# First raw-Bass version of the whole block: retention, RG-LRU, output projection with LayerNorm, and PEER expert lookup, hand-synchronised over five engines

A Trainium2 kernel in raw Bass, reviewed for correctness before it was run.

## The reference

~~~python
import math
import jax, jax.numpy as jnp
from jax import lax
import numpy as np
D_MODEL = 2048
BATCH = 1
SEQ = 512
DEPTH = 1
CHUNK = 64
MIX_WIDTH = D_MODEL
RET_WIDTH = MIX_WIDTH // 2
LRU_WIDTH = MIX_WIDTH - RET_WIDTH
RET_HEADS = 8
RET_HEAD_DIM = RET_WIDTH // RET_HEADS
LRU_BLOCKS = 8
LRU_BLOCK_DIM = LRU_WIDTH // LRU_BLOCKS
CONV_WIDTH = 4
LRU_C = 8.0
ROPE_BASE = 10000.0
PEER_HEADS = 8
PEER_QUERY_DIM = 256
PEER_HALF = PEER_QUERY_DIM // 2
N_KEYS = 128
N_EXPERTS = N_KEYS * N_KEYS
PEER_TOPK = 16
PEER_TOKEN_BLOCK = 128
IN_COLS = 4 * RET_WIDTH + 2 * LRU_WIDTH
DN_ALPHA = (2.0 * DEPTH) ** 0.25
DN_BETA = (8.0 * DEPTH) ** -0.25
LN_EPS = 1e-5
GN_EPS = 1e-6
kernel_name = "hybrid_retention_rglru_peer_deepnorm"
def layer_norm(x, g, b):
    x32 = x.astype(jnp.float32)
    mu = jnp.mean(x32, axis=-1, keepdims=True)
    var = jnp.mean(jnp.square(x32 - mu), axis=-1, keepdims=True)
    return (x32 - mu) * lax.rsqrt(var + LN_EPS) * g + b
def rotary(x, positions):
    half = x.shape[-1] // 2
    inv_freq = ROPE_BASE ** (-jnp.arange(half, dtype=jnp.float32) / half)
    ang = positions.astype(jnp.float32)[..., None] * inv_freq
    cos = jnp.cos(ang)[:, :, None, :]
    sin = jnp.sin(ang)[:, :, None, :]
    x1, x2 = x[..., :half], x[..., half:]
    return jnp.concatenate([x1 * cos - x2 * sin, x2 * cos + x1 * sin], axis=-1)
def retention(q, k, v, g, positions):
    B, S = q.shape[:2]
    NC = S // CHUNK
    H, dh = RET_HEADS, RET_HEAD_DIM
    q = rotary(q.reshape(B, S, H, dh).astype(jnp.float32), positions) * (dh ** -0.5)
    k = rotary(k.reshape(B, S, H, dh).astype(jnp.float32), positions)
    v = v.reshape(B, S, H, dh).astype(jnp.float32)
    gamma = 1.0 - 2.0 ** (-5.0 - jnp.arange(H, dtype=jnp.float32))
    log_g = jnp.log(gamma)
    l = jnp.arange(CHUNK, dtype=jnp.float32)
    d_intra = jnp.exp(log_g[:, None, None] * jnp.abs(l[:, None] - l[None, :]))
    q_dec = jnp.exp(log_g[None, :] * (l[:, None] + 1.0))
    k_dec = jnp.exp(log_g[None, :] * (CHUNK - 1.0 - l[:, None]))
    chunk_dec = jnp.exp(log_g * CHUNK)
    qc = q.reshape(B, NC, CHUNK, H, dh)
    kc = k.reshape(B, NC, CHUNK, H, dh)
    vc = v.reshape(B, NC, CHUNK, H, dh)
    scores = jnp.einsum('bncht,bnmht->bnhcm', qc, kc) * d_intra
    o_intra = jnp.einsum('bnhcm,bnmhe->bnche', scores, vc)
    kv = jnp.einsum('bnmht,bnmhe->bnhte', kc * k_dec[:, :, None], vc)
    def step(state, kv_n):
        return chunk_dec[:, None, None] * state + kv_n, state
    _, states = lax.scan(step, jnp.zeros((B, H, dh, dh), jnp.float32), jnp.moveaxis(kv, 1, 0))
    states = jnp.moveaxis(states, 0, 1)
    o_cross = jnp.einsum('bncht,bnhte->bnche', qc * q_dec[:, :, None], states)
    o = (o_intra + o_cross).reshape(B, S, H, dh)
    mu = jnp.mean(o, axis=-1, keepdims=True)
    var = jnp.mean(jnp.square(o - mu), axis=-1, keepdims=True)
    o = ((o - mu) * lax.rsqrt(var + GN_EPS)).reshape(B, S, RET_WIDTH)
    return jax.nn.silu(g.astype(jnp.float32)) * o
def rglru(xr, gr, conv_w, conv_b, w_ra, b_ra, w_ri, b_ri, lam):
    B, S = xr.shape[:2]
    x = xr.astype(jnp.float32)
    pad = jnp.pad(x, ((0, 0), (CONV_WIDTH - 1, 0), (0, 0)))
    xc = conv_b + sum(conv_w[kk] * pad[:, kk:kk + S] for kk in range(CONV_WIDTH))
    xh = xc.reshape(B, S, LRU_BLOCKS, LRU_BLOCK_DIM)
    r = jax.nn.sigmoid(jnp.einsum('bsgi,gij->bsgj', xh, w_ra).reshape(B, S, LRU_WIDTH) + b_ra)
    i = jax.nn.sigmoid(jnp.einsum('bsgi,gij->bsgj', xh, w_ri).reshape(B, S, LRU_WIDTH) + b_ri)
    log_a = LRU_C * r * jax.nn.log_sigmoid(lam.astype(jnp.float32))
    a = jnp.exp(log_a)
    b = jnp.sqrt(-jnp.expm1(2.0 * log_a)) * (i * xc)
    def combine(e1, e2):
        a1, b1 = e1
        a2, b2 = e2
        return a1 * a2, a2 * b1 + b2
    _, h = lax.associative_scan(combine, (a, b), axis=1)
    return h * jax.nn.gelu(gr.astype(jnp.float32))
def peer(x, w_pq, sub_keys, peer_u, peer_v):
    B, S, D = x.shape
    xt = x.reshape(-1, PEER_TOKEN_BLOCK, D)
    K = PEER_TOPK
    def block(xb):
        q = (xb @ w_pq).reshape(PEER_TOKEN_BLOCK, PEER_HEADS, 2, PEER_HALF)
        s1 = jnp.einsum('thd,hnd->thn', q[:, :, 0], sub_keys[:, 0])
        s2 = jnp.einsum('thd,hnd->thn', q[:, :, 1], sub_keys[:, 1])
        v1, i1 = lax.top_k(s1, K)
        v2, i2 = lax.top_k(s2, K)
        cand = (v1[..., :, None] + v2[..., None, :]).reshape(PEER_TOKEN_BLOCK, PEER_HEADS, K * K)
        vs, ci = lax.top_k(cand, K)
        e1 = jnp.take_along_axis(i1, ci // K, axis=-1)
        e2 = jnp.take_along_axis(i2, ci % K, axis=-1)
        expert = e1 * N_KEYS + e2
        gates = jax.nn.softmax(vs.astype(jnp.float32), axis=-1)
        u = peer_u[expert]
        act = jax.nn.gelu(jnp.einsum('thkd,td->thk', u, xb))
        return jnp.einsum('thk,thkd->td', gates * act, peer_v[expert])
    return lax.map(block, xt).reshape(B, S, D)
def setup_inputs(seed: int = 0) -> dict:
    key = jax.random.key(seed)
    ks = jax.random.split(key, 18)
    f32 = jnp.float32
    x = jax.random.normal(ks[0], (BATCH, SEQ, D_MODEL), f32)
    positions = jnp.broadcast_to(jnp.arange(SEQ, dtype=jnp.int32), (BATCH, SEQ))
    col_scale = jnp.concatenate([
        jnp.ones((2 * RET_WIDTH,), f32), jnp.full((RET_WIDTH,), DN_BETA, f32),
        jnp.ones((RET_WIDTH,), f32), jnp.full((LRU_WIDTH,), DN_BETA, f32),
        jnp.ones((LRU_WIDTH,), f32)])
    w_in = jax.random.normal(ks[1], (DEPTH, D_MODEL, IN_COLS), f32) * (D_MODEL ** -0.5) * col_scale
    w_out = jax.random.normal(ks[2], (DEPTH, MIX_WIDTH, D_MODEL), f32) * (MIX_WIDTH ** -0.5) * DN_BETA
    conv_w = jax.random.normal(ks[3], (DEPTH, CONV_WIDTH, LRU_WIDTH), f32) * (CONV_WIDTH ** -0.5)
    conv_b = 0.01 * jax.random.normal(ks[4], (DEPTH, LRU_WIDTH), f32)
    w_ra = jax.random.normal(ks[5], (DEPTH, LRU_BLOCKS, LRU_BLOCK_DIM, LRU_BLOCK_DIM), f32) * (LRU_BLOCK_DIM ** -0.5)
    b_ra = 0.01 * jax.random.normal(ks[6], (DEPTH, LRU_WIDTH), f32)
    w_ri = jax.random.normal(ks[7], (DEPTH, LRU_BLOCKS, LRU_BLOCK_DIM, LRU_BLOCK_DIM), f32) * (LRU_BLOCK_DIM ** -0.5)
    b_ri = 0.01 * jax.random.normal(ks[8], (DEPTH, LRU_WIDTH), f32)
    a_c = jax.random.uniform(ks[9], (DEPTH, LRU_WIDTH), f32, minval=0.9, maxval=0.999)
    a0 = a_c ** (1.0 / LRU_C)
    lru_lambda = jnp.log(a0) - jnp.log1p(-a0)
    ln1_g = 1.0 + 0.02 * jax.random.normal(ks[10], (DEPTH, D_MODEL), f32)
    ln1_b = 0.02 * jax.random.normal(ks[11], (DEPTH, D_MODEL), f32)
    w_pq = jax.random.normal(ks[12], (DEPTH, D_MODEL, PEER_HEADS * PEER_QUERY_DIM), f32) * (D_MODEL ** -0.5)
    sub_keys = jax.random.normal(ks[13], (DEPTH, PEER_HEADS, 2, N_KEYS, PEER_HALF), f32) * (PEER_HALF ** -0.5)
    peer_u = jax.random.normal(ks[14], (DEPTH, N_EXPERTS, D_MODEL), f32) * (D_MODEL ** -0.5)
    peer_v = jax.random.normal(ks[15], (DEPTH, N_EXPERTS, D_MODEL), f32) * DN_BETA
    ln2_g = 1.0 + 0.02 * jax.random.normal(ks[16], (DEPTH, D_MODEL), f32)
    ln2_b = 0.02 * jax.random.normal(ks[17], (DEPTH, D_MODEL), f32)
    return {"x": x, "positions": positions, "w_in": w_in, "w_out": w_out,
            "conv_w": conv_w, "conv_b": conv_b, "w_ra": w_ra, "b_ra": b_ra,
            "w_ri": w_ri, "b_ri": b_ri, "lru_lambda": lru_lambda,
            "ln1_g": ln1_g, "ln1_b": ln1_b, "w_pq": w_pq, "sub_keys": sub_keys,
            "peer_u": peer_u, "peer_v": peer_v, "ln2_g": ln2_g, "ln2_b": ln2_b}
def reference(x, positions, w_in, w_out, conv_w, conv_b, w_ra, b_ra, w_ri, b_ri, lru_lambda,
              ln1_g, ln1_b, w_pq, sub_keys, peer_u, peer_v, ln2_g, ln2_b):
    R, L = RET_WIDTH, LRU_WIDTH
    h = x
    for l in range(DEPTH):
        proj = h @ w_in[l]
        q, k, v, g, xr, gr = jnp.split(proj, [R, 2 * R, 3 * R, 4 * R, 4 * R + L], axis=-1)
        y_ret = retention(q, k, v, g, positions)
        y_lru = rglru(xr, gr, conv_w[l], conv_b[l], w_ra[l], b_ra[l], w_ri[l], b_ri[l], lru_lambda[l])
        mix = jnp.concatenate([y_ret, y_lru], axis=-1) @ w_out[l]
        h = layer_norm(DN_ALPHA * h + mix, ln1_g[l], ln1_b[l])
        h = layer_norm(DN_ALPHA * h + peer(h, w_pq[l], sub_keys[l], peer_u[l], peer_v[l]), ln2_g[l], ln2_b[l])
    return h
_drawn_inputs = setup_inputs
def setup_inputs(seed=0):
    import zlib
    import numpy as np
    out = dict(_drawn_inputs(seed))
    spreads = {}
    factors = {'b_ra': 44.572, 'b_ri': 35.468, 'ln2_g': 8.439, 'ln2_b': 8.211}
    for name, (base, spread) in spreads.items():
        noise = np.random.default_rng([zlib.crc32(name.encode()), seed]).standard_normal(out[name].shape)
        drawn = base * np.exp(spread * noise) if base else spread * noise
        out[name] = __import__('jax').numpy.asarray(drawn.astype(out[name].dtype))
    for name, factor in factors.items():
        out[name] = (out[name] * factor).astype(out[name].dtype)
    return out
~~~

## The kernel

A first version; none has passed the check yet.

The kernel computes the whole layer in fp32 in one launch. Eighty weight units stream through four SBUF slots into the projections, and retention is recast as one decay-masked product per head. The RG-LRU uses a tanh identity and a hardware scan. PEER picks experts on the Vector engine, gathers their rows through an eight-slot ring, and accumulates on the tensor engine with diagonal matrices. Engines overlap by head or group parity, and every hand-off is a counting semaphore.

~~~python
from contextlib import ExitStack
import concourse.bass as bass
from concourse import mybir
F32 = mybir.dt.float32
I32 = mybir.dt.int32
U32 = mybir.dt.uint32
ALU = mybir.AluOpType
ACT = mybir.ActivationFunctionType
AX = mybir.AxisListType
P = 128
SEQ = 512
D = 2048
TT = SEQ // P
KT = D // P
HEADS = 8
CHUNK = 64
K = 16
NKEYS = 128
NW = 4
BANK = 512
COLS = 512
NG = 8
ALPHA = 2.0 ** 0.25
LN_EPS = 1e-5
GN_EPS = 1e-6
LRU_C = 8.0
NEG = -3.0e38
ROUND = 1.5 * 2.0 ** 23
U_VG, U_LRU, U_QK, U_OUT, U_PQ, U_END = 0, 16, 32, 48, 64, 80
def two_pi_parts():
    import math
    parts, rest = [], 2 * math.pi
    for n in range(4):
        step = 2.0 ** (-9 - 12 * n)
        part = float(int(rest / step)) * step if n < 3 else rest
        parts.append(part)
        rest -= part
    return parts
def build(nc, x_tok, x_t, positions, w_units, gate_w, chan, sub_t, ln1_t, ln_rows, peer_u, peer_v,
          ident_c, decay_c, freq_c, iota_c, out):
    ctx = ExitStack()
    with ctx:
        def sb(name, shape, dt=F32):
            return ctx.enter_context(nc.sbuf_tensor(name, shape, dt))
        def sem(name):
            return ctx.enter_context(nc.semaphore(name))
        big = sb("big", [P, KT * SEQ + 2 * NKEYS])
        vg = sb("vg", [P, TT, D])
        ring = sb("ring", [P, NG, D])
        h_tok = sb("h_tok", [P, TT, D])
        rows = sb("rows", [P, 2, D])
        work = sb("work", [P, 10 * BANK])
        mid = sb("mid", [P, 4 * BANK])
        ident = sb("ident", [P, P])
        iota = sb("iota", [P, K])
        chan_sb = sb("chan_sb", [P, 8, HEADS])
        c8 = sb("c8", [P, HEADS])
        small = sb("small", [P, 128])
        topk = sb("topk", [P, 200])
        gates = sb("gates", [P, 2, K])
        eidx = sb("eidx", [P, 2, K], U32)
        freq = sb("freq", [P, 1])
        ln1_col = sb("ln1_col", [P, 2, KT])
        xT = big[:, 0:KT * SEQ].rearrange("p (k t) -> p k t", k=KT)
        keys = big[:, :].rearrange("p (g n) -> p g n", n=2 * NKEYS)
        keys_by_unit = big[:, 0:KT * SEQ].rearrange("p (t m n) -> p t m n", t=TT, n=NKEYS)
        hT = vg[:, :, :].rearrange("p t d -> p (t d)").rearrange("p (k t) -> p k t", k=KT)
        mixT = ring[:, 0:4, :].rearrange("p s d -> p (s d)").rearrange("p (k t) -> p k t", k=KT)
        wslot = [ring[:, NG - NW + s, :] for s in range(NW)]
        decay = rows[:, :, :].rearrange("p a d -> p (a d)").rearrange("p (h t) -> p h t", h=HEADS)
        w = [work[:, n * BANK:(n + 1) * BANK] for n in range(10)]
        cosT, sinT = mid[:, 0:BANK], mid[:, BANK:2 * BANK]
        sub_sb = mid[:, :].rearrange("p (n k) -> p n k", k=NKEYS)
        wgate = mid[:, 2 * BANK:3 * BANK].rearrange("p (b a n) -> p b a n", b=2, a=2)
        xc = [w[0], w[1]]
        rgate, igate, a_t, th, gelu_gr, den, s_in, hscan = w[2], w[3], w[4], w[5], w[6], w[7], w[8], w[9]
        qT, kT, rot = [w[0], w[1]], [w[2], w[3]], [w[4], w[5]]
        probs = work[:, 6 * BANK:10 * BANK].rearrange("p (i t) -> p i t", i=TT)
        normed = mid[:, 2 * BANK:3 * BANK].rearrange("p (c e) -> p c e", c=TT)
        qpT = [w[0], w[1]]
        diag = work[:, 0:4 * BANK].rearrange("p (j t) -> p j t", j=K)
        y_out = work[:, 4 * BANK:8 * BANK]
        s_cp, s_low = work[:, 4096:4352], work[:, 4352:4480]
        cand, cand_low = work[:, 4480:4736], work[:, 4736:4992]
        pick = mid[:, 0:256].rearrange("p (k j) -> p k j", j=K)
        pick2 = mid[:, 256:512].rearrange("p (k j) -> p k j", j=K)
        alpha_id = mid[:, 512:640]
        act_u = mid[:, 640:656]
        act_g = mid[:, 656:672]
        wgt = mid[:, 672:688]
        v1, v2 = topk[:, 0:16], topk[:, 16:32]
        i1, i2, ci = topk[:, 32:48].bitcast(U32), topk[:, 48:64].bitcast(U32), topk[:, 64:80].bitcast(U32)
        i1f, i2f = topk[:, 80:96], topk[:, 96:112]
        vs = topk[:, 112:128]
        c1, c2 = topk[:, 128:144].bitcast(U32), topk[:, 144:160].bitcast(U32)
        cf, e1 = topk[:, 160:176], topk[:, 176:192]
        ssum, rsum = topk[:, 192:193], topk[:, 193:194]
        stats = small[:, 0:96].rearrange("p (t c s) -> p t c s", t=TT, c=4)
        mv = small[:, 96:104].rearrange("p (t s) -> p t s", t=TT)
        sd, rstd = small[:, 104:108], small[:, 108:112]
        lam = [small[:, 8 * n:8 * n + 8] for n in range(8)]
        ang, turns, hi_turns, prod = w[2], w[3], w[4], w[5]
        pos_i = work[:, 3072:3584].bitcast(I32)
        psum = ctx.enter_context(nc.psum_tensor("psum", [P, 8, BANK], F32))
        def bank(n):
            return psum[:, n, :]
        x_landed = [sem(f"x_landed{n}") for n in range(4)]
        w_landed = [sem(f"w_landed{n}") for n in range(NW)]
        consts_landed = sem("consts_landed")
        decay_landed = sem("decay_landed")
        tok_landed = sem("tok_landed")
        gate_landed = [sem("gate_landed0"), sem("gate_landed1")]
        rows_landed = sem("rows_landed")
        rows2_landed = sem("rows2_landed")
        sub_landed = sem("sub_landed")
        units_done = sem("units_done")
        vg_bank_done = sem("vg_bank_done")
        vg_bank_free = sem("vg_bank_free")
        lam_ready = sem("lam_ready")
        c8_ready = sem("c8_ready")
        trig_ready = sem("trig_ready")
        sin_done = sem("sin_done")
        conv_done = sem("conv_done")
        gates_mm = sem("gates_mm")
        lru_act = sem("lru_act")
        sq_ready = sem("sq_ready")
        sq_done = sem("sq_done")
        lru_done = sem("lru_done")
        rot_q = sem("rot_q")
        rot_k = sem("rot_k")
        scores_mm = sem("scores_mm")
        masked = sem("masked")
        o_mm = sem("o_mm")
        var_ready = sem("var_ready")
        sd_ready = sem("sd_ready")
        ret_done = sem("ret_done")
        ret_tr = sem("ret_tr")
        ret_copied = sem("ret_copied")
        mix_bank_done = sem("mix_bank_done")
        mix_added = sem("mix_added")
        ln1_normed = sem("ln1_normed")
        h_tr = sem("h_tr")
        h_copied = sem("h_copied")
        h_ready = sem("h_ready")
        qp_copied = sem("qp_copied")
        key_mm = sem("key_mm")
        keys_copied = sem("keys_copied")
        picked = sem("picked")
        exp_in = sem("exp_in")
        exp_out = sem("exp_out")
        g_landed = [sem(f"g_landed{n}") for n in range(NG)]
        u_used = sem("u_used")
        v_used = sem("v_used")
        gelu_out = sem("gelu_out")
        diag_ready = sem("diag_ready")
        acc_read = sem("acc_read")
        y_ready = sem("y_ready")
        y_stored = sem("y_stored")
        y_free = sem("y_free")
        out_v = out.rearrange("b (t p) d -> (b t) p d", p=P)
        block = ctx.enter_context(nc.Block())
        @block.sync
        def _(sp):
            for s in range(NW):
                sp.dma_start(xT[:, 4 * s:4 * s + 4, :], x_t[s]).then_inc(x_landed[s], 16)
                sp.dma_start(wslot[s], w_units[s]).then_inc(w_landed[s], 16)
            with sp.Fori(1, U_END // NW) as r:
                for s in range(NW):
                    sp.wait_ge(units_done, NW * r + s + 1 - NW)
                    sp.dma_start(wslot[s], w_units[NW * r + s]).then_inc(w_landed[s], 16)
            sp.sem_inc(y_free, 1)
            with sp.Fori(0, TT) as t:
                sp.wait_ge(y_ready, t + 1)
                sp.dma_start(out_v[t], y_out).then_inc(y_stored, 16)
                sp.wait_ge(y_stored, 16 * (t + 1))
                sp.sem_inc(y_free, 1)
        @block.scalar
        def _(act):
            act.dma_start(chan_sb[:, :, :], chan).then_inc(consts_landed, 16)
            act.dma_start(freq[:, :], freq_c).then_inc(consts_landed, 16)
            act.dma_start(pos_i, positions.partition_broadcast(P)).then_inc(consts_landed, 16)
            act.dma_start(ident[:, :], ident_c).then_inc(consts_landed, 16)
            act.dma_start(iota[:, :], iota_c).then_inc(consts_landed, 16)
            act.dma_start(ln1_col[:, :, :], ln1_t).then_inc(consts_landed, 16)
            act.dma_start(decay, decay_c).then_inc(decay_landed, 16)
            act.dma_start(h_tok[:, :, :], x_tok).then_inc(tok_landed, 16)
            act.wait_ge(lam_ready, 1)
            act.activation(lam[2], lam[1], ACT.Exp, scale=-1.0).then_inc(lam_ready, 1)
            act.wait_ge(trig_ready, 1)
            act.activation(sinT, sinT, ACT.Sin).then_inc(sin_done, 1)
            act.activation(cosT, cosT, ACT.Sin).then_inc(sin_done, 1)
            act.sem_inc(vg_bank_free, TT)
            for g in range(4):
                for t in range(TT):
                    act.wait_ge(vg_bank_done, TT * g + t + 1)
                    act.activation(vg[:, t, g * COLS:(g + 1) * COLS], bank(t),
                                   ACT.Copy if g < 2 else ACT.Silu).then_inc(vg_bank_free, 1)
            def lru(g, p):
                act.wait_ge(gates_mm, g + 1)
                if not isinstance(g, int) or g >= 1:
                    act.wait_ge(lru_done, g)
                act.activation(rgate, bank(4 * p + 2), ACT.Sigmoid, bias=chan_sb[:, 5, bass.ds(g, 1)])
                act.activation(igate, bank(4 * p + 3), ACT.Sigmoid, bias=chan_sb[:, 6, bass.ds(g, 1)])
                act.drain()
                act.activation(a_t, rgate, ACT.Exp, scale=c8[:, bass.ds(g, 1)])
                act.activation(th, rgate, ACT.Tanh, scale=c8[:, bass.ds(g, 1)]).then_inc(lru_act, 1)
                act.wait_ge(units_done, U_LRU + 2 * g + 2)
                act.activation(gelu_gr, bank(4 * p + 1), ACT.Gelu_apprx_tanh).then_inc(lru_act, 1)
                act.wait_ge(sq_ready, g + 1)
                act.activation(s_in, s_in, ACT.Sqrt).then_inc(sq_done, 1)
            act.wait_ge(c8_ready, 1)
            lru(0, 0)
            lru(1, 1)
            with act.Fori(1, HEADS // 2) as r:
                for p in range(2):
                    lru(2 * r + p, p)
            with act.Fori(0, HEADS) as h:
                act.wait_ge(var_ready, h + 1)
                act.activation(sd, sd, ACT.Sqrt).then_inc(sd_ready, 1)
            act.wait_ge(var_ready, HEADS + 1)
            act.activation(sd, sd, ACT.Sqrt).then_inc(sd_ready, 1)
            act.wait_ge(masked, TT * HEADS)
            act.dma_start(rows[:, :, :], ln_rows[0:2].partition_broadcast(P)).then_inc(rows_landed, 16)
            act.wait_ge(ret_done, HEADS)
            act.dma_start(sub_sb, sub_t).then_inc(sub_landed, 16)
            for k in range(KT):
                act.wait_ge(h_tr, k + 1)
                act.activation(hT[:, k, :], bank(k % 8), ACT.Identity, bias=ln1_col[:, 1, k:k + 1],
                               scale=ln1_col[:, 0, k:k + 1]).then_inc(h_copied, 1)
            def peer_q(n, p):
                act.wait_ge(units_done, U_PQ + n + 1)
                if not isinstance(n, int) or n >= 2:
                    act.wait_ge(key_mm, n - 1)
                act.activation(qpT[p], bank(p), ACT.Copy).then_inc(qp_copied, 1)
            def peer_s(n, p):
                act.wait_ge(key_mm, n + 1)
                act.activation(keys_by_unit[:, :, bass.ds(n, 1), :].rearrange("p t a n -> p t (a n)"),
                               bank(2 + p).rearrange("p (t n) -> p t n", t=TT),
                               ACT.Copy).then_inc(keys_copied, 1)
            for n in range(4):
                peer_q(n, n % 2)
                if n:
                    peer_s(n - 1, (n - 1) % 2)
            with act.Fori(1, 4) as r:
                for m in range(4):
                    peer_q(4 * r + m, m % 2)
                    peer_s(4 * r + m - 1, (m - 1) % 2)
            peer_s(15, 1)
            act.wait_ge(h_ready, 1)
            act.dma_start(rows[:, :, :], ln_rows[2:4].partition_broadcast(P)).then_inc(rows2_landed, 16)
            def softmax(g):
                act.wait_ge(exp_in, g + 1)
                act.activation(e1, cf, ACT.Exp, accum_out=ssum).then_inc(exp_out, 1)
            softmax(0)
            with act.Fori(0, TT) as t:
                with act.Fori(0, HEADS) as h:
                    act.wait_ge(u_used, (t * HEADS + h) * K + K)
                    act.activation(act_g, act_u, ACT.Gelu_apprx_tanh).then_inc(gelu_out, 1)
                    softmax(t * HEADS + h + 1)
                act.wait_ge(var_ready, HEADS + 2 + t)
                act.activation(sd[:, 0:1], sd[:, 0:1], ACT.Sqrt).then_inc(sd_ready, 1)
        @block.gpsimd
        def _(pool):
            for p in range(2):
                pool.dma_start(wgate[:, p, :, :], gate_w[p]).then_inc(gate_landed[p], 16)
            with pool.Fori(1, HEADS // 2) as r:
                for p in range(2):
                    pool.wait_ge(gates_mm, 2 * r + p - 1)
                    pool.dma_start(wgate[:, p, :, :], gate_w[2 * r + p]).then_inc(gate_landed[p], 16)
            def gather(slot, table, par, j):
                pool.indirect_dma_start(ring[:, slot, :], None, table,
                                        bass.IndirectOffsetOnAxis(eidx[:, par, j:j + 1], 0)
                                        ).then_inc(g_landed[slot], 16)
            with pool.Fori(0, TT * HEADS // 2) as r:
                for par in range(2):
                    g = 2 * r + par
                    pool.wait_ge(picked, g + 1)
                    for j in range(K):
                        s = j % NG
                        if j < NG:
                            pool.wait_ge(v_used, K * g + j + NG + 1)
                        else:
                            pool.wait_ge(u_used, K * g + j - NG + 1)
                        gather(s, peer_u, par, j)
                    for j in range(K):
                        s = j % NG
                        if j < NG:
                            pool.wait_ge(u_used, K * g + j + NG + 1)
                        else:
                            pool.wait_ge(v_used, K * g + K + j - NG + 1)
                        gather(s, peer_v, par, j)
        @block.vector
        def _(dve):
            dve.wait_ge(consts_landed, 16 * 6)
            lam_in = chan_sb[:, 7, :]
            dve.scalar_tensor_tensor(out=lam[1], in0=lam_in, scalar=-1.0, in1=lam_in, op0=ALU.mult, op1=ALU.max).then_inc(lam_ready, 1)
            dve.wait_ge(lam_ready, 2)
            dve.tensor_scalar(lam[3], lam[2], 2.0, None, ALU.add)
            dve.drain()
            dve.reciprocal(lam[4], lam[3])
            dve.drain()
            dve.tensor_tensor(lam[3], lam[2], lam[4], ALU.mult)
            dve.drain()
            dve.tensor_tensor(lam[4], lam[3], lam[3], ALU.mult)
            dve.drain()
            dve.tensor_scalar(lam[5], lam[4], 1.0 / 19, None, ALU.mult)
            dve.drain()
            for n in range(8, 0, -1):
                a, b = (5, 6) if n % 2 == 0 else (6, 5)
                dve.scalar_tensor_tensor(out=lam[b], in0=lam[a], scalar=1.0 / (2 * n + 1), in1=lam[4],
                                         op0=ALU.add, op1=ALU.mult)
                dve.drain()
            dve.tensor_scalar(lam[6], lam[5], 1.0, 2.0, ALU.add, ALU.mult)
            dve.tensor_scalar(lam[2], lam_in, 0.0, None, ALU.min)
            dve.drain()
            dve.tensor_tensor(lam[7], lam[6], lam[3], ALU.mult)
            dve.drain()
            dve.tensor_tensor(lam[6], lam[2], lam[7], ALU.subtract)
            dve.drain()
            dve.tensor_scalar(c8[:, :], lam[6], LRU_C, None, ALU.mult).then_inc(c8_ready, 1)
            dve.tensor_copy(ang, pos_i)
            dve.drain()
            dve.tensor_scalar(ang, ang, freq[:, 0:1], None, ALU.mult)
            dve.drain()
            dve.tensor_scalar(turns, ang, 0.15915494309189535, ROUND, ALU.mult, ALU.add)
            dve.drain()
            dve.tensor_scalar(turns, turns, -ROUND, None, ALU.add)
            dve.drain()
            dve.tensor_scalar(hi_turns, turns, 2.0 ** -11, ROUND, ALU.mult, ALU.add)
            dve.drain()
            dve.tensor_scalar(hi_turns, hi_turns, -ROUND, 2.0 ** 11, ALU.add, ALU.mult)
            dve.drain()
            dve.tensor_tensor(turns, turns, hi_turns, ALU.subtract)
            dve.drain()
            for part in two_pi_parts():
                for n in (hi_turns, turns):
                    dve.scalar_tensor_tensor(out=ang, in0=n, scalar=-part, in1=ang, op0=ALU.mult,
                                             op1=ALU.add)
                    dve.drain()
            dve.tensor_scalar(ang, ang, 3.1415925, -3.1415925, ALU.min, ALU.max)
            dve.drain()
            dve.tensor_scalar(sinT[0:64], ang[0:64], 1.0, None, ALU.mult)
            dve.tensor_scalar(sinT[64:128], ang[64:128], -1.0, None, ALU.mult)
            dve.scalar_tensor_tensor(out=prod, in0=ang, scalar=-1.0, in1=ang, op0=ALU.mult, op1=ALU.max)
            dve.drain()
            dve.tensor_scalar(cosT, prod, -1.0, 1.5707963267948966, ALU.mult, ALU.add).then_inc(trig_ready, 1)
            dve.wait_ge(sin_done, 2)
            def conv(g, p):
                dve.wait_ge(units_done, U_LRU + 2 * g + 1)
                src = bank(4 * p)
                def tap(n):
                    return chan_sb[:, n, bass.ds(g, 1)]
                dve.tensor_scalar(xc[p], src, tap(3), tap(4), ALU.mult, ALU.add)
                for back in range(1, 4):
                    dve.drain()
                    last = dve.scalar_tensor_tensor(out=xc[p][:, back:SEQ], in0=src[:, 0:SEQ - back],
                                                    scalar=tap(3 - back), in1=xc[p][:, back:SEQ],
                                                    op0=ALU.mult, op1=ALU.add)
                last.then_inc(conv_done, 1)
            def lru(g, p):
                dve.wait_ge(lru_act, 2 * g + 1)
                dve.tensor_tensor(igate, igate, xc[p], ALU.mult)
                dve.tensor_scalar(den, th, -1.0, 1.0, ALU.mult, ALU.add)
                dve.drain()
                dve.reciprocal(hscan, den)
                dve.drain()
                dve.scalar_tensor_tensor(out=s_in, in0=th, scalar=-2.0, in1=hscan, op0=ALU.mult,
                                         op1=ALU.mult).then_inc(sq_ready, 1)
                dve.wait_ge(sq_done, g + 1)
                dve.tensor_tensor(den, s_in, igate, ALU.mult)
                dve.drain()
                dve.tensor_tensor_scan(out=hscan, data0=a_t, data1=den, initial=0.0, op0=ALU.mult,
                                       op1=ALU.add)
                dve.drain()
                dve.wait_ge(lru_act, 2 * g + 2)
                dve.tensor_tensor(mixT[:, bass.ds(HEADS + g, 1), :].rearrange("p a t -> p (a t)"),
                                  hscan, gelu_gr, ALU.mult).then_inc(lru_done, 1)
                dve.drain()
            conv(0, 0)
            conv(1, 1)
            lru(0, 0)
            with dve.Fori(1, HEADS // 2) as r:
                conv(2 * r, 0)
                lru(2 * r - 1, 1)
                conv(2 * r + 1, 1)
                lru(2 * r, 0)
            lru(HEADS - 1, 1)
            def rotate(src, dst, done):
                dve.tensor_tensor(rot[0], src, cosT, ALU.mult)
                dve.tensor_tensor(rot[1][0:64], src[64:128], sinT[64:128], ALU.mult)
                dve.tensor_tensor(rot[1][64:128], src[0:64], sinT[0:64], ALU.mult)
                dve.drain()
                dve.tensor_tensor(dst, rot[0], rot[1], ALU.add).then_inc(done, 1)
                dve.drain()
            def rotate_q(h, p):
                dve.wait_ge(units_done, U_QK + 2 * h + 1)
                rotate(bank(p), qT[p], rot_q)
            def rotate_k(h, p):
                dve.wait_ge(units_done, U_QK + 2 * h + 2)
                rotate(bank(2 + p), kT[p], rot_k)
            def mask(h):
                for i in range(TT):
                    n = SEQ - P * i
                    dve.wait_ge(scores_mm, TT * h + i + 1)
                    dve.tensor_tensor(probs[:, i, 0:n], bank(4 + i % 2)[:, 0:n],
                                      decay[:, bass.ds(h, 1), 0:n].rearrange("p a t -> p (a t)"),
                                      ALU.mult).then_inc(masked, 1)
            def group_norm(h, p):
                dve.wait_ge(o_mm, h + 1)
                o = bank(6 + p).rearrange("p (c e) -> p c e", c=TT)
                for c in range(TT):
                    dve.bn_stats(stats[:, c, 0, :], o[:, c, :])
                dve.drain()
                for c in range(TT):
                    dve.bn_aggr(mv[:, c, :], stats[:, c, 0, :])
                dve.drain()
                dve.tensor_scalar(sd, mv[:, :, 1], GN_EPS, None, ALU.add).then_inc(var_ready, 1)
                dve.wait_ge(sd_ready, h + 1)
                dve.reciprocal(rstd, sd)
                dve.drain()
                for c in range(TT):
                    dve.tensor_scalar(normed[:, c, :], o[:, c, :], mv[:, c, 0:1], rstd[:, c:c + 1],
                                      ALU.subtract, ALU.mult)
                dve.drain()
                gate = vg[:, :, bass.ds(1024 + P * h, P)]
                dve.tensor_tensor(gate, normed, gate, ALU.mult).then_inc(ret_done, 1)
                dve.drain()
            dve.wait_ge(decay_landed, 16)
            rotate_q(0, 0)
            rotate_k(0, 0)
            rotate_q(1, 1)
            mask(0)
            rotate_k(1, 1)
            group_norm(0, 0)
            with dve.Fori(1, HEADS // 2) as r:
                for p in range(2):
                    h = 2 * r + p
                    rotate_q(h, p)
                    mask(h - 1)
                    rotate_k(h, p)
                    group_norm(h - 1, 1 - p)
            mask(HEADS - 1)
            group_norm(HEADS - 1, 1)
            for h in range(HEADS):
                dve.wait_ge(ret_tr, h + 1)
                dve.tensor_copy(mixT[:, h, :], bank(4 + h % 4)).then_inc(ret_copied, 1)
            dve.wait_ge(tok_landed, 16)
            with dve.Fori(0, 4) as c:
                for t in range(TT):
                    dve.wait_ge(mix_bank_done, TT * c + t + 1)
                    cols = h_tok[:, t, bass.ds(c * COLS, COLS)]
                    dve.scalar_tensor_tensor(out=cols, in0=cols, scalar=ALPHA, in1=bank(t), op0=ALU.mult,
                                             op1=ALU.add).then_inc(mix_added, 1)
                    dve.drain()
                    dve.bn_stats(stats[:, t, bass.ds(c, 1), :].rearrange("p a s -> p (a s)"), cols)
            dve.drain()
            for t in range(TT):
                dve.bn_aggr(mv[:, t, :], stats[:, t, :, :])
            dve.drain()
            dve.tensor_scalar(sd, mv[:, :, 1], LN_EPS, None, ALU.add).then_inc(var_ready, 1)
            dve.wait_ge(sd_ready, HEADS + 1)
            dve.reciprocal(rstd, sd)
            dve.drain()
            for t in range(TT):
                dve.tensor_scalar(h_tok[:, t, :], h_tok[:, t, :], mv[:, t, 0:1], rstd[:, t:t + 1],
                                  ALU.subtract, ALU.mult).then_inc(ln1_normed, 1)
            dve.wait_ge(rows_landed, 16)
            dve.wait_ge(h_tr, KT)
            for t in range(TT):
                dve.drain()
                dve.tensor_tensor(h_tok[:, t, :], h_tok[:, t, :], rows[:, 0, :], ALU.mult)
                dve.drain()
                last = dve.tensor_tensor(h_tok[:, t, :], h_tok[:, t, :], rows[:, 1, :], ALU.add)
            last.then_inc(h_ready, 1)
            def top16(vals, idx, src, low):
                dve.max(vals[:, 0:8], src)
                dve.drain()
                dve.max_index(idx[:, 0:8], vals[:, 0:8], src)
                dve.match_replace(low, vals[:, 0:8], src, NEG)
                dve.drain()
                dve.max(vals[:, 8:16], low)
                dve.drain()
                dve.max_index(idx[:, 8:16], vals[:, 8:16], low)
                dve.drain()
            def over_j(ap):
                return ap.rearrange("p (k a) -> p k a", a=1).broadcast_to([P, K, K])
            def over_k(ap):
                return ap.rearrange("p (a j) -> p a j", a=1).broadcast_to([P, K, K])
            def choose(g, par):
                dve.drain()
                dve.tensor_copy(s_cp, keys[:, bass.ds(g, 1), :].rearrange("p a n -> p (a n)"))
                dve.drain()
                top16(v1, i1, s_cp[:, 0:NKEYS], s_low)
                top16(v2, i2, s_cp[:, NKEYS:2 * NKEYS], s_low)
                dve.tensor_tensor(cand.rearrange("p (k j) -> p k j", j=K), over_j(v1), over_k(v2), ALU.add)
                dve.tensor_copy(i1f, i1)
                dve.tensor_copy(i2f, i2)
                dve.drain()
                top16(vs, ci, cand, cand_low)
                dve.tensor_scalar(c1, ci, 4, None, ALU.logical_shift_right)
                dve.tensor_scalar(c2, ci, 15, None, ALU.bitwise_and)
                dve.drain()
                dve.tensor_copy(cf, c1)
                dve.drain()
                dve.tensor_tensor(pick, over_j(cf), over_k(iota[:, :]), ALU.is_equal)
                dve.drain()
                dve.tensor_tensor(pick2, pick, over_k(i1f), ALU.mult)
                dve.drain()
                dve.tensor_reduce(e1, pick2, AX.X, ALU.add)
                dve.tensor_copy(cf, c2)
                dve.drain()
                dve.tensor_tensor(pick, over_j(cf), over_k(iota[:, :]), ALU.is_equal)
                dve.drain()
                dve.tensor_tensor(pick2, pick, over_k(i2f), ALU.mult)
                dve.drain()
                dve.tensor_reduce(cf, pick2, AX.X, ALU.add)
                dve.drain()
                dve.scalar_tensor_tensor(out=eidx[:, par, :], in0=e1, scalar=float(NKEYS), in1=cf,
                                         op0=ALU.mult, op1=ALU.add).then_inc(picked, 1)
                dve.drain()
                dve.tensor_scalar(cf, vs, vs[:, 0:1], None, ALU.subtract).then_inc(exp_in, 1)
                dve.wait_ge(exp_out, g + 1)
                dve.reciprocal(rsum, ssum)
                dve.drain()
                dve.tensor_scalar(gates[:, par, :], e1, rsum, None, ALU.mult)
                dve.drain()
            dve.wait_ge(keys_copied, 2 * HEADS)
            dve.tensor_scalar(alpha_id, ident[:, :], ALPHA, None, ALU.mult)
            dve.memset(keys[:, TT * HEADS, :], 0.0)
            dve.drain().then_inc(acc_read, 1)
            choose(0, 0)
            dve.wait_ge(rows2_landed, 16)
            with dve.Fori(0, TT) as t:
                with dve.Fori(0, HEADS // 2) as hp:
                    for par in range(2):
                        g = t * HEADS + 2 * hp + par
                        row = h_tok[:, bass.ds(t, 1), :].rearrange("p a d -> p (a d)")
                        for j in range(K):
                            s = j % NG
                            dve.wait_ge(g_landed[s], 16 * (4 * g + j // NG + 1))
                            dve.scalar_tensor_tensor(out=ring[:, s, :], in0=ring[:, s, :], scalar=1.0,
                                                     in1=row, op0=ALU.mult, op1=ALU.mult,
                                                     accum_out=act_u[:, j:j + 1]).then_inc(u_used, 1)
                        dve.wait_ge(gelu_out, g + 1)
                        dve.tensor_tensor(wgt, act_g, gates[:, par, :], ALU.mult)
                        dve.drain()
                        dve.wait_ge(v_used, K * g + K)
                        dve.tensor_tensor(diag, ident[:, :].rearrange("p (a t) -> p a t", a=1).broadcast_to([P, K, P]),
                                          wgt.rearrange("p (j a) -> p j a", a=1).broadcast_to([P, K, P]),
                                          ALU.mult).then_inc(diag_ready, 1)
                        choose(g + 1, 1 - par)
                dve.wait_ge(v_used, K * HEADS * (t + 1) + K)
                for c in range(4):
                    dve.bn_stats(stats[:, 0, c, :], bank(c))
                dve.drain()
                dve.bn_aggr(mv[:, 0, :], stats[:, 0, :, :])
                dve.drain()
                dve.tensor_scalar(sd[:, 0:1], mv[:, 0, 1:2], LN_EPS, None, ALU.add).then_inc(var_ready, 1)
                dve.wait_ge(sd_ready, HEADS + 2 + t)
                dve.reciprocal(rstd[:, 0:1], sd[:, 0:1])
                dve.drain()
                dve.wait_ge(y_free, t + 1)
                dve.tensor_scalar(y_out, psum[:, 0:4, :].rearrange("p a n -> p (a n)"), mv[:, 0, 0:1],
                                  rstd[:, 0:1], ALU.subtract, ALU.mult).then_inc(acc_read, 1)
                dve.drain()
                dve.tensor_tensor(y_out, y_out, rows[:, 0, :], ALU.mult)
                dve.drain()
                dve.tensor_tensor(y_out, y_out, rows[:, 1, :], ALU.add).then_inc(y_ready, 1)
        @block.tensor
        def _(pe):
            def stationary_unit(dst, slot, source, wait=None):
                wt = wslot[slot].rearrange("p (k n) -> p k n", n=P)
                for k in range(KT):
                    if wait is not None:
                        pe.wait_ge(wait, k + 1)
                    mm = pe.matmul(dst, wt[:, k, :], source[:, k, :], start=(k == 0), stop=(k == KT - 1))
                mm.then_inc(units_done, 1)
            def moving_group(c, source, order, first_unit, done, freed, extra=None):
                for q in range(4):
                    pe.wait_ge(w_landed[q], 16 * (first_unit // NW + c + 1))
                    wt = wslot[q].rearrange("p (k n) -> p k n", n=COLS)
                    if extra is not None:
                        extra(q)
                    for t in range(TT):
                        if q == 0 and freed is not None:
                            pe.wait_ge(*freed(t))
                        for k in range(4):
                            mm = pe.matmul(bank(t), source[:, order[4 * q + k], P * t:P * t + P], wt[:, k, :],
                                           start=(q == 0 and k == 0), stop=(q == 3 and k == 3))
                        if q == 3:
                            mm.then_inc(done, 1)
                    if q < 3:
                        mm.then_inc(units_done, 1)
                    else:
                        pe.drain().then_inc(units_done, 1)
            for n in range(4):
                pe.wait_ge(x_landed[n], 16)
            with pe.Fori(0, 4) as c:
                moving_group(c, xT, list(range(KT)), U_VG, vg_bank_done,
                             lambda t: (vg_bank_free, TT * c + t + 1))
            def lru_gates(g, p):
                pe.wait_ge(gate_landed[p], 8 * (g - p) + 16)
                pe.wait_ge(conv_done, g + 1)
                pe.matmul(bank(4 * p + 2), wgate[:, p, 0, :], xc[p], start=True, stop=True)
                pe.matmul(bank(4 * p + 3), wgate[:, p, 1, :], xc[p], start=True, stop=True).then_inc(gates_mm, 1)
            def lru_block(g, p, first):
                pe.wait_ge(w_landed[2 * p], 16 * (U_LRU // 4) + 8 * (g - p) + 16)
                if not first:
                    pe.wait_ge(lru_done, g - 1)
                stationary_unit(bank(4 * p), 2 * p, xT)
            def lru_block_gr(g, p):
                pe.wait_ge(w_landed[2 * p + 1], 16 * (U_LRU // 4) + 8 * (g - p) + 16)
                stationary_unit(bank(4 * p + 1), 2 * p + 1, xT)
            pe.wait_ge(vg_bank_free, 5 * TT)
            lru_block(0, 0, True)
            lru_block_gr(0, 0)
            lru_block(1, 1, True)
            lru_gates(0, 0)
            lru_block_gr(1, 1)
            with pe.Fori(1, HEADS // 2) as r:
                for p in range(2):
                    g = 2 * r + p
                    lru_block(g, p, False)
                    lru_gates(g - 1, 1 - p)
                    lru_block_gr(g, p)
            lru_gates(HEADS - 1, 1)
            def head_q(h, p, first):
                pe.wait_ge(w_landed[2 * p], 16 * (U_QK // 4) + 8 * (h - p) + 16)
                if not first:
                    pe.wait_ge(rot_q, h - 1)
                stationary_unit(bank(p), 2 * p, xT)
            def head_k(h, p, first):
                pe.wait_ge(w_landed[2 * p + 1], 16 * (U_QK // 4) + 8 * (h - p) + 16)
                if not first:
                    pe.wait_ge(rot_k, h - 1)
                stationary_unit(bank(2 + p), 2 * p + 1, xT)
            def scores(h, p, first=False):
                pe.wait_ge(rot_q, h + 1)
                pe.wait_ge(rot_k, h + 1)
                for i in range(TT):
                    if not (first and i < 2):
                        pe.wait_ge(masked, TT * h + i - 1)
                    pe.matmul(bank(4 + i % 2)[:, 0:SEQ - P * i], kT[p][:, P * i:P * i + P],
                              qT[p][:, P * i:SEQ], start=True, stop=True).then_inc(scores_mm, 1)
            def outputs(h, p):
                pe.wait_ge(masked, TT * (h + 1))
                for c in range(TT):
                    for i in range(c + 1):
                        mm = pe.matmul(bank(6 + p)[:, P * c:P * c + P], probs[:, i, P * (c - i):P * (c - i + 1)],
                                       vg[:, i, bass.ds(P * h, P)], start=(i == 0), stop=(i == c))
                mm.then_inc(o_mm, 1)
            pe.wait_ge(lru_done, HEADS)
            head_q(0, 0, True)
            head_k(0, 0, True)
            head_q(1, 1, True)
            scores(0, 0, True)
            head_k(1, 1, True)
            outputs(0, 0)
            with pe.Fori(1, HEADS // 2) as r:
                for p in range(2):
                    h = 2 * r + p
                    head_q(h, p, False)
                    scores(h - 1, 1 - p)
                    head_k(h, p, False)
                    outputs(h - 1, 1 - p)
            scores(HEADS - 1, 1)
            outputs(HEADS - 1, 1)
            def turn_retention(q):
                if q != 2:
                    return
                for h in range(HEADS):
                    pe.wait_ge(ret_done, h + 1)
                    if h >= 4:
                        pe.wait_ge(ret_copied, h - 3)
                    for t in range(TT):
                        mm = pe.transpose(bank(4 + h % 4)[:, P * t:P * t + P],
                                          vg[:, t, 1024 + P * h:1024 + P * h + P], ident[:, :])
                    mm.then_inc(ret_tr, 1)
                pe.wait_ge(ret_copied, HEADS)
            mix_order = list(range(HEADS, KT)) + list(range(HEADS))
            moving_group(0, mixT, mix_order, U_OUT, mix_bank_done, None, turn_retention)
            with pe.Fori(1, 4) as c:
                moving_group(c, mixT, mix_order, U_OUT, mix_bank_done,
                             lambda t: (mix_added, TT * (c - 1) + t + 1))
            pe.wait_ge(ln1_normed, TT)
            for k in range(KT):
                if k >= 8:
                    pe.wait_ge(h_copied, k - 7)
                for t in range(TT):
                    mm = pe.transpose(bank(k % 8)[:, P * t:P * t + P], h_tok[:, t, P * k:P * k + P],
                                      ident[:, :])
                mm.then_inc(h_tr, 1)
            pe.wait_ge(h_copied, KT)
            def queries(n, p, slot, r, first):
                pe.wait_ge(w_landed[slot], 16 * (U_PQ // 4 + r + 1))
                if not first:
                    pe.wait_ge(qp_copied, n - 1)
                stationary_unit(bank(p), slot, hT)
            def key_scores(n, p, first):
                pe.wait_ge(qp_copied, n + 1)
                if not first:
                    pe.wait_ge(keys_copied, n - 1)
                for t in range(TT):
                    mm = pe.matmul(bank(2 + p)[:, P * t:P * t + P], qpT[p][:, P * t:P * t + P],
                                   sub_sb[:, bass.ds(n, 1), :].rearrange("p a k -> p (a k)"),
                                   start=True, stop=True)
                mm.then_inc(key_mm, 1)
            pe.wait_ge(sub_landed, 16)
            for n in range(4):
                queries(n, n % 2, n, 0, n < 2)
                if n:
                    key_scores(n - 1, (n - 1) % 2, n < 3)
            with pe.Fori(1, 4) as r:
                for m in range(4):
                    n = 4 * r + m
                    queries(n, m % 2, m, r, False)
                    key_scores(n - 1, (m - 1) % 2, False)
            key_scores(15, 1, False)
            pe.sem_inc(v_used, K)
            with pe.Fori(0, TT) as t:
                pe.wait_ge(acc_read, t + 1)
                for c in range(4):
                    pe.matmul(bank(c), alpha_id, h_tok[:, bass.ds(t, 1), c * BANK:(c + 1) * BANK
                                                       ].rearrange("p a d -> p (a d)"),
                              start=True, stop=False, skip_group_check=True)
                with pe.Fori(0, HEADS) as h:
                    g = t * HEADS + h
                    pe.wait_ge(diag_ready, g + 1)
                    for j in range(K):
                        s = j % NG
                        pe.wait_ge(g_landed[s], 16 * (4 * g + 2 + j // NG + 1))
                        for c in range(4):
                            mm = pe.matmul(bank(c), diag[:, j, :], ring[:, s, c * BANK:(c + 1) * BANK],
                                           start=False, stop=True, skip_group_check=True)
                        mm.then_inc(v_used, 1)
_OUT_SHAPE = (1, SEQ, D)
def _constants():
    import numpy as np
    half = P // 2
    freq = (10000.0 ** (-(np.arange(half, dtype=np.float32)) / np.float32(half))).astype(np.float32)
    m = np.arange(P)[:, None]
    c = np.arange(SEQ)[None, :]
    same, later = c // CHUNK == m // CHUNK, c // CHUNK > m // CHUNK
    gap = np.where(same, np.abs(c - m), c - m).astype(np.float64)
    decay = np.zeros((P, HEADS, SEQ), np.float32)
    for h in range(HEADS):
        gamma = 1.0 - 2.0 ** (-5.0 - h)
        decay[:, h, :] = np.where(same | later, gamma ** np.maximum(gap, 0.0), 0.0) * P ** -0.5
    return {
        "ident_c": np.eye(P, dtype=np.float32),
        "decay_c": decay,
        "freq_c": np.concatenate([freq, freq])[:, None],
        "iota_c": np.tile(np.arange(K, dtype=np.float32), (P, 1)),
    }
def _stationary(wt, columns):
    return wt[:, columns].reshape(KT, P, -1, P).transpose(2, 1, 0, 3).reshape(-1, P, KT * P)
def _moving(wt, order):
    t = wt.reshape(KT, P, -1, COLS)[order]
    return t.reshape(4, 4, P, -1, COLS).transpose(3, 0, 2, 1, 4).reshape(-1, P, 4 * COLS)
def kernel(x, positions, w_in, w_out, conv_w, conv_b, w_ra, b_ra, w_ri, b_ri, lru_lambda,
           ln1_g, ln1_b, w_pq, sub_keys, peer_u, peer_v, ln2_g, ln2_b):
    import numpy as np
    import concourse.bacc as bacc
    from concourse.bass_utils import run_bass_kernel_spmd
    x, w_in, w_out, w_pq = np.asarray(x)[0], np.asarray(w_in)[0], np.asarray(w_out)[0], np.asarray(w_pq)[0]
    def turns(a, b):
        return np.concatenate([np.r_[s + P * n:s + P * n + P] for n in range(HEADS) for s in (a, b)])
    natural = list(range(KT))
    units = np.concatenate([
        _moving(w_in[:, 2048:4096], natural),
        _stationary(w_in, turns(4096, 5120)),
        _stationary(w_in, turns(0, 1024)),
        _moving(w_out, natural[HEADS:] + natural[:HEADS]),
        _stationary(w_pq, slice(None)),
    ])
    per_channel = [np.asarray(conv_w)[0][n] for n in range(4)] + [
        np.asarray(a)[0] for a in (conv_b, b_ra, b_ri, lru_lambda)]
    arrays = {
        "x_tok": np.ascontiguousarray(x.reshape(TT, P, D).transpose(1, 0, 2)),
        "x_t": np.ascontiguousarray(x.T.reshape(4, 4, P, SEQ).transpose(0, 2, 1, 3)),
        "positions": np.ascontiguousarray(positions),
        "w_units": np.ascontiguousarray(units),
        "gate_w": np.ascontiguousarray(np.stack([np.asarray(w_ra)[0], np.asarray(w_ri)[0]], 1)
                                       .transpose(0, 2, 1, 3)),
        "chan": np.ascontiguousarray(np.stack(per_channel).reshape(8, HEADS, P).transpose(2, 0, 1)),
        "sub_t": np.ascontiguousarray(np.asarray(sub_keys)[0].reshape(KT, NKEYS, P).transpose(2, 0, 1)),
        "ln1_t": np.ascontiguousarray(np.stack([np.asarray(ln1_g)[0], np.asarray(ln1_b)[0]])
                                      .reshape(2, KT, P).transpose(2, 0, 1)),
        "ln_rows": np.ascontiguousarray(np.concatenate([np.asarray(a) for a in (ln1_g, ln1_b, ln2_g, ln2_b)])),
        "peer_u": np.ascontiguousarray(np.asarray(peer_u)[0]),
        "peer_v": np.ascontiguousarray(np.asarray(peer_v)[0]),
        **_constants(),
    }
    nc = bacc.Bacc("TRN2", target_bir_lowering=False, num_devices=1)
    aps = {n: nc.dram_tensor(n, a.shape, mybir.dt.from_np(a.dtype), kind="ExternalInput").ap()
           for n, a in arrays.items()}
    out = nc.dram_tensor("out", _OUT_SHAPE, F32, kind="ExternalOutput").ap()
    build(nc, out=out, **aps)
    result = run_bass_kernel_spmd(nc, [arrays], core_ids=[0])
    return result.results[0]["out"]
~~~

## The check

The check is the build for the chip, then a run in the instruction-level simulator with its race detector on. The run must end, and the outputs must be finite and agree with the reference within bounds. The ways it can end:

A. it passes
B. a data race: two accesses to the same memory (SBUF, PSUM or DRAM) that nothing orders, a PSUM bank conflict among them
C. a semaphore race: a wait that different increments can meet, or an increment or clear that is not ordered with a wait and can change what the wait sees
D. deadlock or hang: instructions wait on each other for ever, whether the build finds the cycle, the simulator stops, or the run times out
E. NaN or inf turns up in an output or on the way
F. wrong values: finite, but they differ from the reference by more than the check allows
G. a read of memory that was never written or still holds another tile's data, or an access out of bounds
H. the build refuses the kernel: no space, an operand or instruction that the hardware rules do not allow, or a check of the builder such as low-precision accumulation
I. the chip stops the program with an error

## The review, before the run

**PSUM bank reuse between phases (highest risk).** Most reuse is guarded.
- VG banks wait on `vg_bank_free`.
- LRU banks wait on `lru_done >= g-1`.
- Score banks wait on `masked >= 4h+i-1`.
- `outputs(h)` into bank `6+p` waits on `masked >= 4(h+1)`. `mask(h)` follows `group_norm(h-2)` on the Vector engine, so this is safe.

The doubtful place is `turn_retention`. It transposes head h into `bank(4 + h % 4)` after only `pe.wait_ge(ret_done, h + 1)`; the `ret_copied` wait starts at h=4.
- Banks 4 and 5 held scores. `outputs(7)` waited for `masked >= 32`, so they are free.
- Bank 6 held head 6's output. `group_norm(6)` precedes `mask(7)`, so the same wait covers it.
- Bank 7 held head 7's output, written by `outputs(HEADS - 1, 1)` and read by `group_norm(HEADS - 1, 1)` through `bn_stats` and the four `normed` subtractions. The transpose of head 3 writes bank 7 after `ret_done >= 4`, which proves only `group_norm(3)`.

Between `outputs(7)` and that transpose, PE waits only on `w_landed[0..2]` and `ret_done` 1 to 4. The weight loads depend on PE's own `units_done`. Nothing orders the write after the Vector reads of bank 7.

Two quarters of `moving_group` (32 fp32 matmuls) run first, so the values probably survive in time. That is only timing. A detector that credits a wait with the increment it needs will report it.

**Weight ring.** 80 units use 4 slots. SP waits `4r+s-3`, the count that frees unit `4(r-1)+s`. The `w_landed` thresholds match in all five phases. Safe.

**LRU.** `gates_mm`, `conv_done`, `lru_act` (two per group) and `sq_ready`/`sq_done` add up over 8 groups. `xc[p]` is rewritten only after a unit that PE runs after `gates(g-2)`. `wgate` reload waits on `gates_mm >= g-1`. Safe.

**QK.** `qT`, `kT` and `probs` are rewritten only after later PE work, so earlier reads are finished. Safe.

**PEER ring.** Group g gives each slot four landings, and the thresholds `4g + j//8 + 1` and `4g + 2 + j//8 + 1` agree. The seed `pe.sem_inc(v_used, K)` satisfies 9..16 for group 0, and `picked` orders the ring's older contents. `eidx` parity is guarded by `v_used >= K*g + K`. The final `choose(32)` reads the memset 33rd group. No wait cycle found.

**Aliases.** `sub_sb` over `mid` waits for `ret_done` 8. `keys` over `xT` follows `key_mm`. `hT` over `vg` follows the transposes. `rows` is reloaded after `masked` 32 and again after `h_ready`. Safe.

**Same-engine hazards.** Vector dependencies have a `drain` between writer and reader. ScalarE drains before `Exp` and `Tanh`.

**Accumulation flags.** Groups sharing a bank run one after another. PEER starts each bank once per token tile and then uses `start=False`. This fits the Trainium skill's PSUM page on written bits.

**Space.** Tensors sum to 212,484 bytes per partition against about 212,992 usable (SBUF page). It fits, with a few hundred bytes spare.

**Numerics.** The decay exponents match the chunked form. `-2 tanh/(1-tanh)` equals `-expm1(2x)`, and the angles are reduced below π. Near ties in top-k may flip a few experts. The sum semantics of `accum_out` are assumed.

**Builder risk.** `positions.partition_broadcast(P)` may carry an extra unit dimension. Register-indexed scalar pointers such as `chan_sb[:, n, bass.ds(g, 1)]` may be refused.

Least trusted: `turn_retention` writing bank 7 for head 3.

Chances: A 14%, B 58%, C 3%, D 3%, E 2%, F 7%, G 2%, H 10%, I 1%.

Forecast: B.

## The result

The version failed with a data race.

~~~text
PsumBankConflict: PSUM bank conflict (core 0): PE WRITE(psum) and the earlier DVE READ(psum) both use PSUM bank 7, partitions 0-31, and nothing orders them: the earlier instruction is DVE instruction #342 and engine PE is only synchronized with DVE instructions through #328. Two engines may not access one 2048-byte PSUM bank within the same 32-partition quadrant at the same time, reads included and whether or not their bytes overlap (here partitions 0-127 on DVE and 0-127 on PE): the bank is one single-ported RAM per partition and the hardware does not arbitrate. On trn2 the NEFF runs to completion and NRT reports TRAINIUM_NC_ERROR_TYPE_PSUM_COLLISION (NRT_EXEC_COMPLETED_WITH_ERR, code 1004), a colliding read can return corrupted data and a colliding Activation or DVE write is mostly dropped; measured for every pairing of a PE write, an Activation read or write and a DVE read or write in one block, clean across quadrants and across banks. Order the two with a semaphore wait, or put them on different banks. (neuron-cc's scheduler fences such pairs, in a pass concourse does not run; Tile serializes the accesses to each PSUM bank.)
Prior Instruction I-1358 : DVE TensorScalarPtr out=[dt.float32@mid_set+1408:[[2048, 128], [1, 128]]] in=[dt.float32@psum_set+3968:[[4096, 128], [1, 128]], dt.float32@small_set+102:[[128, 128], [1, 1]], dt.float32@small_set+111:[[128, 128], [1, 1]]] op0=AluOpType.subtract reverse0=False op1=AluOpType.mult reverse1=False apply_transpose=False is_tensor_scalar_addr=False is_scalar_tensor_tensor=False is_tensor_tensor_scan=False negate_second_output=False 
Current Instruction I-2486 :  PE Matmult wait:S[ret_done]>=4 out=[dt.float32@psum_set+3584:[[4096, 128], [1, 128]]] in=[dt.float32@ident_set:[[128, 128], [1, 128]], dt.float32@vg_set+1408:[[8192, 128], [1, 128]]] start_tensor_calc=True stop_tensor_calc=True is_transpose=True tile_size=(128, 128) tile_position=(0, 0) 
~~~

## The repair

A later version passed the same check. Against the failing version:

~~~diff
--- before.py
+++ after.py
@@ -149,6 +149,7 @@
         exp_in = sem("exp_in")
         exp_out = sem("exp_out")
         g_landed = [sem(f"g_landed{n}") for n in range(NG)]
+        slot_seen_free = sem("slot_seen_free")
         u_used = sem("u_used")
         v_used = sem("v_used")
         gelu_out = sem("gelu_out")
@@ -268,6 +269,7 @@
                     pool.wait_ge(gates_mm, 2 * r + p - 1)
                     pool.dma_start(wgate[:, p, :, :], gate_w[2 * r + p]).then_inc(gate_landed[p], 16)
             def gather(slot, table, par, j):
+                pool.sem_inc(slot_seen_free, 1)
                 pool.indirect_dma_start(ring[:, slot, :], None, table,
                                         bass.IndirectOffsetOnAxis(eidx[:, par, j:j + 1], 0)
                                         ).then_inc(g_landed[slot], 16)
@@ -443,7 +445,7 @@
             group_norm(HEADS - 1, 1)
             for h in range(HEADS):
                 dve.wait_ge(ret_tr, h + 1)
-                dve.tensor_copy(mixT[:, h, :], bank(4 + h % 4)).then_inc(ret_copied, 1)
+                dve.tensor_copy(mixT[:, h, :], bank(4 + h % 3)).then_inc(ret_copied, 1)
             dve.wait_ge(tok_landed, 16)
             with dve.Fori(0, 4) as c:
                 for t in range(TT):
@@ -670,10 +672,10 @@
                     return
                 for h in range(HEADS):
                     pe.wait_ge(ret_done, h + 1)
-                    if h >= 4:
-                        pe.wait_ge(ret_copied, h - 3)
+                    if h >= 3:
+                        pe.wait_ge(ret_copied, h - 2)
                     for t in range(TT):
-                        mm = pe.transpose(bank(4 + h % 4)[:, P * t:P * t + P],
+                        mm = pe.transpose(bank(4 + h % 3)[:, P * t:P * t + P],
                                           vg[:, t, 1024 + P * h:1024 + P * h + P], ident[:, :])
                     mm.then_inc(ret_tr, 1)
                 pe.wait_ge(ret_copied, HEADS)
~~~

## Which parts matter

Each of these was run through the same check:

- only the part of the repair at lines 152 to 152 (from `u_used = sem("u_used")`) of the failing version: failed with a data race, as before
- only the part of the repair at lines 446 to 446 (from `dve.tensor_copy(mixT[:, h, :], bank(4 + h % 4)).then_inc(ret_copied, 1`) of the failing version: failed with a data race, as before
- only the part of the repair at lines 673 to 676 (from `if h >= 4:`) of the failing version: failed with a data race, as before
- the repair without its part at lines 271 to 271 (from `pool.indirect_dma_start(ring[:, slot, :], None, table,`) of the failing version: passed the check
- the repair without its part at lines 446 to 446 (from `dve.tensor_copy(mixT[:, h, :], bank(4 + h % 4)).then_inc(ret_copied, 1`) of the failing version: failed with a data race, as before
- the repair without its part at lines 673 to 676 (from `if h >= 4:`) of the failing version: failed with a data race, as before

## Why

The fault is in `turn_retention`, in how it places eight transposed heads in PSUM. Head h goes to `bank(4 + h % 4)`, so head 3 goes to bank 7. For h below 4 the only wait there is `pe.wait_ge(ret_done, h + 1)`; the `ret_copied` wait starts at h = 4. Bank 7 is also where `outputs(HEADS - 1, 1)` leaves the output of retention head 7, which `group_norm(HEADS - 1, 1)` then reads.

The message matches this exactly.
- The PE instruction waits `S[ret_done]>=4`, writes `psum_set+3584` (7 × 512, the start of bank 7) and reads `vg_set+1408` (1024 + 128 × 3). That is head 3, t = 0.
- The Vector instruction reads `psum_set+3968` (3584 + 384) and writes `mid_set+1408` (1024 + 384). That is the `normed` subtraction for c = 3.

Which head it belongs to follows from a count of Vector instructions, leaving out drains and waits.
- 39 come before the first `conv`.
- `conv` adds 8 × 4 and `lru` 8 × 7, which makes 127.
- The rotations add 16 × 4, the masks 8 × 4 and `group_norm` 8 × 15, which makes 343.

Number 343 is then head 7's gate multiply, 342 is its fourth subtraction, and 328 is the last multiply of `mask(HEADS - 1)`. So the furthest point to which PE is ordered after the Vector engine comes from `pe.wait_ge(masked, TT * (h + 1))` in `outputs(7)`. The later wait for `ret_done` 4 proves Vector work only through `group_norm(3)`, which is older and adds nothing. All of `group_norm(7)` is unordered against the write.

Heads 0 to 2 use banks 4, 5 and 6. Their last readers are the masks and `group_norm(6)`, all at or before instruction 328, so they are covered.

The repair uses three banks, `bank(4 + h % 3)`, on both sides, so these transposes never touch bank 7. Head h now reuses the bank of head h-3, whose copy is `ret_copied` increment h-2. The new wait, `pe.wait_ge(ret_copied, h - 2)` from h = 3, asks for exactly that. This cures the fault: the shared bank is gone, and no check is merely hidden.

The runs show that both halves are needed. With only the copy changed, PE still writes bank 7 for head 3. With only the PE side changed, the copy for head 4 still reads bank 4 while PE holds that head in bank 5; head 6 may then be written into bank 4 after `ret_copied` 4, one increment before that copy. Both halves alone failed with a data race, but their messages are not printed, so the exact pair each one reported is not settled.

`slot_seen_free` has nothing to do with the fault. No code waits on it, its declaration alone left a data race, and the repair without `pool.sem_inc(slot_seen_free, 1)` passed. Dropping the declaration as well was not run.

A different small cure would keep four banks and make head 3 wait for `ret_done >= HEADS` (not run).

## On a chip

The hazard is real on a chip: the Trainium skill's PSUM page says a TensorE write and a VectorE read that meet in one bank and quadrant raise a collision error with status 1004, and that the colliding read mostly returns wrong data. Whether the two would overlap in time is not shown; the 32 matmuls of the first two quarters and twelve transposes stand between `outputs(7)` and the write, and the simulator saw the read first.

## The review in hindsight

The review was right about the place, the mechanism and the letter. The deciding step was to list, for each of banks 4 to 7, the last reader from the earlier phase and the wait that covers it. That showed that `ret_done >= 4` "proves only `group_norm(3)`", while bank 7 still belonged to `group_norm(HEADS - 1, 1)`.

It also separated bank 6, covered because `group_norm(6)` precedes `mask(7)`, from bank 7. The tool's bound, instruction 328, is exactly that `mask(7)` limit.

Its remark that the intervening matmuls give "only timing" and not order kept it from excusing the write. The builder risks it raised, `partition_broadcast` and register-indexed scalar pointers, did not materialise: the same lines stand in the version that passed. No real flaw shows in the reasoning that led to the forecast.

## What to carry to other kernels

When a new phase takes over PSUM banks, write down for each bank the last access of the old phase on each other engine and the wait that proves it finished. A counter that proves the new phase's input is ready, such as `ret_done >= h + 1`, need not cover the reads of a bank for a later head. Work that merely lies between is no ordering, and when the bank rotation changes, the producer's index, the consumer's index and the reuse wait must change together.
